# Attention and gated-mixing layer with product-key expert retrieval

A Trainium2 kernel in Tile, and a series of changes to it. Each change is traced through the code, then its result is given.

Five tiles of 128 tokens pass through the layer in two groups, `(0, SAMPLE)` and `(1, 2, 3)`. In `gemm` each pair of weight chunks is loaded into `raw` from the sync queue, ScalarE rounds it into `whi`, VectorE or GpSimd writes the remainder into `wlo`, and TensorE accumulates three products per chunk in a PSUM tile of tag `acc`. Attention, spatial gating and routing are generators in `side`, which `pump` advances between chunks. The first group's experts are fetched row by row with `indirect_dma_start` in `bg`, paced by `tick` and by `after`, while the second group runs all experts as dense products. Semaphores and slots follow from the recorded reads and writes of each tile, and a tile takes its slot at its first write.

## The inputs

The reference program's inputs, by name, type and shape:

~~~text
x_prompt: float32 [1, 512, 2048]
x_sample: float32 [8, 16, 2048]
cache_k_swa: float32 [1, 8, 128, 2, 64]
cache_v_swa: float32 [1, 8, 128, 2, 64]
norm_mix_g: float32 [1, 2048]
w_in: float32 [1, 2048, 7424]
sgu_norm_g: float32 [1, 1024]
sgu_w_s: float32 [1, 8, 128, 128]
sgu_b_s: float32 [1, 8, 128]
attn_sinks: float32 [1, 16]
rel_bias_table: float32 [32, 16]
w_branch_attn: float32 [1, 1024, 2048]
w_branch_sgu: float32 [1, 1024, 2048]
w_out: float32 [1, 2048, 2048]
norm_ffn_g: float32 [1, 2048]
peer_w_query: float32 [1, 2048, 2048]
peer_sub_keys: float32 [1, 8, 2, 128, 128]
peer_expert_u: float32 [1, 16384, 2048]
peer_expert_v: float32 [1, 16384, 2048]
norm_final_g: float32 [2048]
~~~

## The kernel

This version passes the check below.

~~~python
import math
from contextlib import ExitStack
import concourse.bass as bass
import concourse.tile as tile
from concourse import mybir
F32 = mybir.dt.float32
F32R = mybir.dt.float32r
I32 = mybir.dt.int32
U32 = mybir.dt.uint32
AF = mybir.ActivationFunctionType
ALU = mybir.AluOpType
AX = mybir.AxisListType
PSUM = bass.MemoryType.PSUM
DRAM = bass.MemoryType.DRAM
D = 2048
KC = 16
EPS = 1e-6
NB = 14
BLK_Q, BLK_VS, BLK_U, BLK_GA, BLK_GB = 0, 2, 4, 6, 10
NEG = -1e30
SAMPLE = 4
LEAD = 12
RATE_A = 1.35
RATE_Q = 0.6
RATE_W = 1.2
RATE_C = 1.5
RATE_D = 1.5
SQ = 0.6
SW = 1.6
SA = 0.8
S1 = 0.7
N_SLOT = 10
N_EV = 3
N_LOAD = 4
N_STAGE = 6
N_W = 5
D_W = 6
D_RAW = 4
D_STAGE = 5
D_LOAD = 4
N_RAW = 4
N_ACC = 6
ACT_OH = 2
LOWG = -600
PLG = 2
EL = 4
SP = 1.5
SP1 = 1.5
EARLY = 8
RATE_T = 1.5
RATE_B = 1.35
RATE_G = 1.0
PLQ = 2
def body(tc, A, O):
    nc = tc.nc
    with ExitStack() as ctx:
        const = ctx.enter_context(tc.tile_pool(name="const", bufs=1))
        dr = ctx.enter_context(tc.tile_pool(name="dr", bufs=1, space=DRAM))
        mt = ctx.enter_context(tc.tile_pool(name="mt", bufs=12))
        gp = ctx.enter_context(tc.tile_pool(name="gp", bufs=1))
        pa = ctx.enter_context(tc.tile_pool(name="pa", bufs=N_ACC, space=PSUM))
        pm = ctx.enter_context(tc.tile_pool(name="pm", bufs=8 - N_ACC, space=PSUM))
        cfg = dict(s=N_SLOT, e=N_EV, b=N_LOAD, S=N_STAGE, raw=N_RAW, w=N_W)
        work = ExitStack()
        pools = {}
        def open_work(name):
            pools["wk"] = work.enter_context(tc.tile_pool(name="wk" + name, bufs=1, reuse_waits="tile"))
            pools["st"] = work.enter_context(tc.tile_pool(name="st" + name, bufs=1, reuse_waits="tile"))
        open_work("a")
        uid = [0]
        def nm(s):
            uid[0] += 1
            return f"{s}_{uid[0]}"
        def mtile(shape, dt=F32):
            return mt.tile(shape, dt, name=nm("m"), tag="m")
        def slot(shape=(128, 512), dt=F32):
            return pools["wk"].tile(list(shape), dt, name=nm("s"), tag="s", bufs=cfg["s"])
        def stage(shape=(128, 512), dt=F32):
            return pools["wk"].tile(list(shape), dt, name=nm("S"), tag="S", bufs=cfg["S"])
        def evs(shape=(128, 512)):
            return pools["wk"].tile(list(shape), F32, name=nm("e"), tag="e", bufs=cfg["e"])
        def load(src, shape=(128, 512)):
            t = pools["wk"].tile(list(shape), F32, name=nm("b"), tag="b", bufs=cfg["b"])
            nc.sync.dma_start(t, src)
            return t
        def acc():
            return pa.tile([128, 512], F32, name=nm("acc"), tag="acc")
        def misc(shape=(128, 512)):
            return pm.tile(list(shape), F32, name=nm("pm"), tag="pm")
        ident = const.tile([128, 128], F32, name="ident")
        nc.sync.dma_start(ident, A["ident"])
        io128 = const.tile([128, 128], F32, name="io128")
        nc.gpsimd.iota(io128, pattern=[[1, 128]], base=0, channel_multiplier=0,
                       allow_small_or_imprecise_dtypes=True)
        eps = const.tile([128, 1], F32, name="eps")
        nc.vector.memset(eps, EPS)
        io16 = const.tile([128, 16], F32, name="io16")
        nc.gpsimd.iota(io16, pattern=[[1, 16]], base=0, channel_multiplier=0,
                       allow_small_or_imprecise_dtypes=True)
        gmix = const.tile([128, KC], F32, name="gmix")
        nc.sync.dma_start(gmix, A["gmix"])
        kT_all = [slot() for _ in range(2)]
        for kv in range(2):
            nc.vector.memset(kT_all[kv], 0.0)
        v_all = slot((128, 4, 128))
        stats = const.tile([128, 208], F32, name="stats")
        nstat = [0]
        def stat(w=1):
            nstat[0] += w
            assert nstat[0] <= 208
            return stats[:, nstat[0] - w:nstat[0]]
        def rstd(ss, n, name):
            r = stat()
            nc.scalar.activation(r, ss, AF.Sqrt, bias=eps, scale=1.0 / n)
            nc.vector.reciprocal(r, r)
            return r
        def split(hi, lo, src, scale=None, E=None):
            if scale is None:
                mark[0] = nc.scalar.copy(hi, src).ins
                (E or nc.vector).tensor_sub(lo, src, hi.bitcast(F32))
            else:
                nc.scalar.activation(hi, src, AF.Copy, scale=scale)
                nc.vector.scalar_tensor_tensor(lo, src, scale, hi.bitcast(F32),
                                               op0=ALU.mult, op1=ALU.subtract)
        bg = []
        nlo = [0]
        deep = [False]
        pl = [0]
        mark = [None]
        def after(ins):
            if mark[0] is not None:
                tc.add_manual_dep(ins, mark[0].name, mybir.DependencyInfo(
                    mybir.DependencyClass.Sync, mybir.DependencyReason.DATA), reason="pace")
        due = [0.0]
        def tick(n):
            due[0] += n
            while due[0] >= 1.0 and bg:
                due[0] -= 1.0
                while bg:
                    try:
                        with tc.high_priority(offset=LOWG):
                            next(bg[0])
                        break
                    except StopIteration:
                        bg.pop(0)
        side = []
        steps = [S1, 0.0]
        def pump(n=None):
            steps[1] += steps[0] if n is None else n
            while steps[1] >= 1.0:
                steps[1] -= 1.0
                while side:
                    try:
                        next(side[0])
                        break
                    except StopIteration:
                        side.pop(0)
        def drain():
            while side:
                pump(1)
        def gemm(lhs, k0, K, src, evict, ticks=0, width=512):
            n = len(lhs)
            accs = [acc() for _ in range(n)]
            for kc in range(K // 2):
                raw = pools["st"].tile([128, 2, width], F32, name=nm("raw"), tag="raw", bufs=cfg["raw"])
                nc.sync.dma_start(raw, src[:, 2 * kc:2 * kc + 2, :])
                for kk in range(2):
                    k = 2 * kc + kk
                    hi = pools["st"].tile([128, width], F32R, name=nm("whi"), tag="whi", bufs=cfg["w"])
                    lo = pools["st"].tile([128, width], F32R, name=nm("wlo"), tag="wlo", bufs=cfg["w"])
                    nlo[0] += 1
                    m = pl[0]
                    split(hi, lo, raw[:, kk, :], E=nc.gpsimd if m and nlo[0] % m == 0 else None)
                    for i in range(n):
                        xh, xl = lhs[i][0][:, k0 + k, :], lhs[i][1][:, k0 + k, :]
                        o = accs[i][:, 0:width]
                        nc.tensor.matmul(o, xh, hi, start=(k == 0), stop=False)
                        nc.tensor.matmul(o, xh, lo, start=False, stop=False)
                        nc.tensor.matmul(o, xl, hi, start=False, stop=(k == K - 1))
                pump()
                tick(ticks / 2)
            for i in range(n):
                evict(i, accs[i])
        bvd = dr.tile([16, 128, 384], F32, name="bvd")
        def bias_table():
            for _ in range(6):
                yield
            tab = evs((32, 16))
            nc.sync.dma_start(tab, A["table"])
            oh = evs((32, 384))
            nc.sync.dma_start(oh, A["onehot"])
            p = misc()
            nc.tensor.matmul(p[:16, :384], tab, oh, start=True, stop=True)
            bv = evs((16, 384))
            nc.vector.tensor_copy(bv, p[:16, :384])
            for r in range(0, 128, 32):
                nc.sync.dma_start(bvd[:, r:r + 32, :], bv.unsqueeze(1).to_broadcast([16, 32, 384]))
                yield
        def bias_src(g):
            return bass.AP(tensor=bvd.tensor, offset=bvd.offset + g * 128 * 384 + 127,
                           ap=[[383, 128], [8 * 128 * 384, 2], [1, 256]])
        def softmax(S, sink):
            c = const.tile([128, 8], F32, name=nm("c8"), tag="c8", bufs=8)
            mx, nmx, es, sm = c[:, 0:2], c[:, 2:4], c[:, 4:6], c[:, 6:8]
            nc.vector.tensor_reduce(mx, S, axis=AX.X, op=ALU.max)
            nc.vector.tensor_max(mx, mx, sink)
            nc.vector.tensor_scalar_mul(nmx, mx, -1.0)
            nc.vector.tensor_sub(es, sink, mx)
            yield
            nc.scalar.activation(es, es, AF.Exp)
            for kv in range(2):
                nc.scalar.activation(S[:, kv, :], S[:, kv, :], AF.Exp, bias=nmx[:, kv:kv + 1],
                                     accum_out=sm[:, kv:kv + 1])
            yield
            nc.vector.tensor_add(sm, sm, es)
            nc.vector.reciprocal(sm, sm)
            for kv in range(2):
                nc.scalar.activation(S[:, kv, :], S[:, kv, :], AF.Copy, scale=sm[:, kv:kv + 1])
            yield
        def staggered(gens):
            live = []
            gens = list(gens)
            while gens or live:
                for g in list(live):
                    if next(g, 1):
                        live.remove(g)
                if gens:
                    live.append(gens.pop(0))
                    next(live[-1])
                if live:
                    yield
        def att_prompt(ti, qT, sinks, osT):
            nk = 1 if ti == 0 else 2
            c0 = 128 * (2 - nk)
            kn = 128 * nk
            def scores(half, gg, Ss):
                S = stage((128, 2, 256))
                Ss.append(S)
                nc.sync.dma_start(S, bias_src(half * 4 + gg))
                nc.gpsimd.memset(S[0:64, :, 192:256], NEG)
                nc.gpsimd.memset(S[64:128, :, 0:64], NEG)
                ps = misc((128, 2, 256))
                for kv in range(2):
                    nc.tensor.matmul(ps[:, kv, c0:], qT[half][:, gg, :],
                                     kT_all[kv][:, ti * 128 + 128 - kn:ti * 128 + 128],
                                     start=True, stop=True)
                Sv = S[:, :, c0:]
                nc.vector.scalar_tensor_tensor(Sv, ps[:, :, c0:], 0.125, Sv, op0=ALU.mult, op1=ALU.add)
                yield from softmax(Sv, sinks[:, half * 4 + gg, :])
            for half in range(2):
                Ss = []
                yield from staggered(scores(half, gg, Ss) for gg in range(4))
                po = misc()
                for kv in range(2):
                    for kb in range(2 - nk, 2):
                        pt = misc((128, 4, 128))
                        for gg in range(4):
                            nc.tensor.transpose(pt[:, gg, :], Ss[gg][:, kv, kb * 128:kb * 128 + 128], ident)
                        PT = stage()
                        nc.scalar.copy(PT, pt.rearrange("p g t -> p (g t)"))
                        yield
                        nc.tensor.matmul(po[kv * 64:kv * 64 + 64, :],
                                         v_all[:, ti - 1 + kb, kv * 64:kv * 64 + 64], PT,
                                         start=(kb == 2 - nk), stop=(kb == 1))
                pv = po.rearrange("p (g t) -> p g t", g=4)
                split(osT[0][:, half * 4:half * 4 + 4, :], osT[1][:, half * 4:half * 4 + 4, :], pv)
                yield
        def sample_consts(vnat, out):
            vnd = dr.tile([128, 128], F32, name="vnd")
            nc.sync.dma_start(vnd, vnat)
            yield
            kc = mtile([128, 2, 8, 128])
            nc.vector.memset(kc, 0.0)
            for kv in range(2):
                nc.sync.dma_start(kc[kv * 64:kv * 64 + 64, kv], A["kcT"][kv * 64:kv * 64 + 64])
            vc = mtile([128, 8, 128])
            nc.sync.dma_start(vc, A["vc"])
            sk = stat(2)
            nc.sync.dma_start(sk, A["sinks_s"])
            bias = slot((128, 2, 144))
            for kv in range(2):
                nc.sync.dma_start(bias[:, kv, :],
                                  bass.AP(tensor=bvd.tensor, offset=bvd.offset + kv * 8 * 128 * 384 + 127,
                                          ap=[[128 * 384, 8], [383, 16], [1, 144]]))
            vn = mtile([16, 8, 128])
            nc.sync.dma_start(vn, vnd.rearrange("(b t) d -> t b d", b=8))
            out.extend((kc, vc, vn, sk, bias))
            yield
        def att_sample(qT, kTn, C, osT):
            kc, vc, vn, sk, bias = C
            def one(b):
                ps = misc((128, 2, 256))
                qb = stage((128, 8, 16))
                for half in range(2):
                    nc.vector.tensor_copy(qb[:, half * 4:half * 4 + 4, :], qT[half][:, :, b * 16:b * 16 + 16])
                qb2 = qb.rearrange("p g q -> p (g q)")
                for kv in range(2):
                    nc.tensor.matmul(ps[:, kv, 0:128], qb2, kc[:, kv, b, :], start=True, stop=True)
                    nc.tensor.matmul(ps[:, kv, 128:144], qb2, kTn[:, kv, b * 16:b * 16 + 16],
                                     start=True, stop=True)
                S = stage((128, 2, 144))
                nc.vector.scalar_tensor_tensor(S, ps[:, :, 0:144], 0.125, bias, op0=ALU.mult, op1=ALU.add)
                yield from softmax(S, sk)
                pt = misc((128, 4, 128))
                for kv in range(2):
                    nc.tensor.transpose(pt[:, kv, :], S[:, kv, 0:128], ident)
                    nc.tensor.transpose(pt[0:16, 2 + kv, :], S[:, kv, 128:144], ident)
                PT = stage((128, 4, 128))
                nc.scalar.copy(PT[:, 0:2, :], pt[:, 0:2, :])
                nc.scalar.copy(PT[0:16, 2:4, :], pt[0:16, 2:4, :])
                yield
                po = misc()
                for kv in range(2):
                    o = po[kv * 64:kv * 64 + 64, 0:128]
                    nc.tensor.matmul(o, vc[:, b, kv * 64:kv * 64 + 64], PT[:, kv, :], start=True, stop=False)
                    nc.tensor.matmul(o, vn[:, b, kv * 64:kv * 64 + 64], PT[0:16, 2 + kv, :], start=False, stop=True)
                pv = po[:, 0:128].rearrange("p (g q) -> p g q", g=8)
                split(osT[0][:, 0:8, b * 16:b * 16 + 16], osT[1][:, 0:8, b * 16:b * 16 + 16], pv)
            yield from staggered(one(b) for b in range(8))
        def sgu(ti, zd, osT):
            smp = ti == SAMPLE
            vg = []
            ss = stat(3)
            for hf in range(2):
                v = load(zd[hf])
                g = stage()
                nc.scalar.activation(g, v, AF.Gelu_apprx_tanh)
                nc.scalar.activation(v, g, AF.Square, accum_out=ss[:, hf:hf + 1])
                vg.append(g)
            nc.vector.tensor_add(ss[:, 2:3], ss[:, 0:1], ss[:, 1:2])
            r = rstd(ss[:, 2:3], 1024, "rv")
            yield
            bt = stat(8)
            nc.sync.dma_start(bt, A["bs_s" if smp else "bs"])
            for hf in range(2):
                c = slice(hf * 512, hf * 512 + 512)
                v = vg[hf]
                sgb = load(A["sgu_g"][:, c].to_broadcast([128, 512]))
                nc.vector.scalar_tensor_tensor(v, v, r, sgb, op0=ALU.mult, op1=ALU.mult)
                if smp:
                    nc.sync.dma_start(O["new_sgu"][:, c], v)
                if smp:
                    w = stage((128, 4, 128))
                    nc.vector.memset(w, 0.0)
                    for b in range(8):
                        nc.sync.dma_start(w[b * 16:b * 16 + 16, :, b * 16:b * 16 + 16],
                                          A["wsT"][0:16, hf * 4:hf * 4 + 4, 0:16])
                else:
                    w = load(A["wsT"][:, hf * 4:hf * 4 + 4, :], (128, 4, 128))
                nc.gpsimd.affine_select(w, w, pattern=[[0, 4], [1, 128]], base=0,
                                        channel_multiplier=-1, compare_op=ALU.is_ge, fill=0.0)
                u = load(zd[2 + hf])
                nc.scalar.activation(u, u, AF.Gelu_apprx_tanh)
                ps = misc((128, 4, 128))
                for j in range(4):
                    nc.tensor.matmul(ps[:, j, :], w[:, j, :], v[:, j * 128:j * 128 + 128],
                                     start=True, stop=True)
                for j in range(4):
                    cj = slice(j * 128, j * 128 + 128)
                    nc.vector.scalar_tensor_tensor(u[:, cj], ps[:, j, :], bt[:, hf * 4 + j:hf * 4 + j + 1],
                                                   u[:, cj], op0=ALU.add, op1=ALU.mult)
                yield
                pt = misc((128, 4, 128))
                for j in range(4):
                    nc.tensor.transpose(pt[:, j, :], u[:, j * 128:j * 128 + 128], ident)
                split(osT[0][:, hf * 4:hf * 4 + 4, :], osT[1][:, hf * 4:hf * 4 + 4, :], pt)
                yield
        route = {}
        def prep(G, xgT, r1, order):
            for i, c in order:
                if c == 0:
                    xgT.append((mtile([128, KC, 128], F32R), mtile([128, KC, 128], F32R)))
                xh, xl = xgT[i]
                k = slice(4 * c, 4 * c + 4)
                x = stage((128, 4, 128))
                nc.sync.dma_start(x, A["xT"][G[i]][:, k, :])
                (nc.gpsimd if len(G) == 3 else nc.vector).tensor_mul(
                    x, x, gmix[:, k].unsqueeze(2).to_broadcast([128, 4, 128]))
                split(xh[:, k, :], xl[:, k, :], x)
                yield
            for i, ti in enumerate(G):
                s4 = stat(5)
                for c in range(4):
                    xn = load(A["xn"][ti][:, c * 512:c * 512 + 512])
                    nc.scalar.activation(xn, xn, AF.Square, accum_out=s4[:, c:c + 1])
                nc.vector.tensor_reduce(s4[:, 4:5], s4[:, 0:4], axis=AX.X, op=ALU.add)
                r1.append(rstd(s4[:, 4:5], D, "r1"))
                yield
        sinks = const.tile([128, 8, 2], F32, name="sinks")
        nc.sync.dma_start(sinks, A["sinks"])
        def mix(G, xgT, r1, ticks):
            n = len(G)
            half = lambda: (lambda t: (t[:, 0], t[:, 1]))(mtile([128, 2, 8, 128], F32R))
            zd = [[dr.tile([128, 512], F32, name=nm("zd")) for _ in range(4)] for _ in G]
            gd = [[dr.tile([128, 512], F32, name=nm("gd")) for _ in range(4)] for _ in G]
            kTn, C = None, []
            if SAMPLE in G:
                kTn = slot((128, 2, 128))
                nc.vector.memset(kTn, 0.0)
            def ev_kv(i, a):
                while len(r1) < n:
                    pump(1)
                ti = G[i]
                kn = evs((128, 128))
                nc.scalar.activation(kn, a[:, 0:128], AF.Copy, scale=r1[i])
                vt = slot((128, 128)) if ti == SAMPLE else v_all[:, ti, :]
                nc.scalar.activation(vt, a[:, 128:256], AF.Copy, scale=r1[i])
                if ti == 3:
                    nc.sync.dma_start(O["new_k_p"], kn)
                    nc.sync.dma_start(O["new_v_p"], vt)
                if ti == SAMPLE:
                    nc.sync.dma_start(O["new_k_s"], kn)
                    nc.sync.dma_start(O["new_v_s"], vt)
                    side.append(sample_consts(vt, C))
                pt = misc()
                nc.tensor.transpose(pt[:, 0:128], kn, ident)
                for kv in range(2):
                    h = slice(kv * 64, kv * 64 + 64)
                    nc.scalar.copy(kTn[h, kv, :] if ti == SAMPLE else kT_all[kv][h, ti * 128:ti * 128 + 128],
                                   pt[h, 0:128])
            late_ticks, ticks = ticks, (RATE_B if ticks else 0)
            gemm(xgT, 0, KC, A["w_kv"], ev_kv, ticks, width=256)
            qT = [[slot((128, 4, 128)) for _ in range(2)] for _ in G]
            for nb in range(2):
                def ev_q(i, a):
                    qn = evs()
                    nc.scalar.activation(qn, a, AF.Copy, scale=r1[i])
                    pt = misc((128, 4, 128))
                    for j in range(4):
                        nc.tensor.transpose(pt[:, j, :], qn[:, j * 128:j * 128 + 128], ident)
                    nc.scalar.copy(qT[i][nb], pt)
                gemm(xgT, 0, KC, A["w_in"][BLK_Q + nb], ev_q, ticks)
            at = [half() for _ in G]
            for i, ti in enumerate(G):
                if ti == SAMPLE:
                    side.append(att_sample(qT[i], kTn, C, at[i]))
                else:
                    side.append(att_prompt(ti, qT[i], sinks, at[i]))
            for nb in range(4):
                def ev_z(i, a):
                    z = evs()
                    nc.scalar.activation(z, a, AF.Copy, scale=r1[i])
                    nc.sync.dma_start(zd[i][nb], z)
                gemm(xgT, 0, KC, A["w_in"][BLK_VS + nb], ev_z, ticks)
            ticks = late_ticks
            h1 = [stat() for _ in G]
            for i in range(n):
                nc.vector.tensor_scalar_mul(h1[i], r1[i], 0.5)
            for nb in range(4):
                def ev_gb(i, a):
                    z = evs()
                    nc.scalar.activation(z, a, AF.Tanh, scale=h1[i])
                    nc.sync.dma_start(gd[i][nb], z)
                gemm(xgT, 0, KC, A["w_in"][BLK_GB + nb], ev_gb, ticks)
            hs = [mtile([128, D]) for _ in G]
            for nb in range(4):
                cs = slice(nb * 512, nb * 512 + 512)
                def ev_ga(i, a):
                    nc.scalar.activation(hs[i][:, cs], a, AF.Tanh, scale=h1[i])
                gemm(xgT, 0, KC, A["w_in"][BLK_GA + nb], ev_ga, ticks)
            drain()
            sg = [half() for _ in G]
            for i, ti in enumerate(G):
                side.append(sgu(ti, zd[i], sg[i]))
            pace = steps[0]
            steps[0] = SP if n == 3 else SP1
            for nb in range(4):
                cs = slice(nb * 512, nb * 512 + 512)
                def ev_pa(i, a):
                    h = hs[i][:, cs]
                    nc.vector.scalar_tensor_tensor(h, h, 1.0, a, op0=ALU.add, op1=ALU.mult)
                gemm(at, 0, 8, A["w_pa"][nb], ev_pa, ticks)
            drain()
            steps[0] = pace
            if n == 2:
                side.append(first(nextg, EARLY))
            hT = [(mtile([128, KC, 128], F32R), mtile([128, KC, 128], F32R)) for _ in G]
            for nb in range(4):
                cs = slice(nb * 512, nb * 512 + 512)
                def ev_pb(i, a):
                    t = load(gd[i][nb])
                    nc.vector.scalar_tensor_tensor(t, t, 1.0, a, op0=ALU.add, op1=ALU.mult)
                    nc.vector.tensor_add(t, t, hs[i][:, cs])
                    pt = misc((128, 4, 128))
                    for j in range(4):
                        nc.tensor.transpose(pt[:, j, :], t[:, j * 128:j * 128 + 128], ident)
                    s = slice(nb * 4, nb * 4 + 4)
                    split(hT[i][0][:, s, :], hT[i][1][:, s, :], pt, scale=0.5)
                gemm(sg, 0, 8, A["w_pb"][nb], ev_pb, ticks)
            x2T = [(mtile([128, KC, 128], F32R), mtile([128, KC, 128], F32R)) for _ in G]
            x1d = [dr.tile([128, D], F32, name=nm("x1d")) for _ in G]
            xgd = [dr.tile([128, D], F32, name=nm("xgd")) for _ in G]
            s4 = [stat(5) for _ in G]
            for nb in range(4):
                cs = slice(nb * 512, nb * 512 + 512)
                gf = evs()
                nc.sync.dma_start(gf, A["gffn"][:, cs].to_broadcast([128, 512]))
                def ev_o(i, a):
                    t = load(A["xn"][G[i]][:, cs])
                    nc.vector.tensor_add(t, t, a)
                    nc.sync.dma_start(x1d[i][:, cs], t)
                    xg = evs()
                    nc.scalar.activation(xg, t, AF.Square, accum_out=s4[i][:, nb:nb + 1])
                    nc.vector.tensor_mul(xg, t, gf)
                    if n == 2:
                        nc.sync.dma_start(xgd[i][:, cs], xg)
                    pt = misc((128, 4, 128))
                    for j in range(4):
                        nc.tensor.transpose(pt[:, j, :], xg[:, j * 128:j * 128 + 128], ident)
                    s = slice(nb * 4, nb * 4 + 4)
                    split(x2T[i][0][:, s, :], x2T[i][1][:, s, :], pt)
                gemm(hT, 0, KC, A["w_out"][nb], ev_o, ticks)
            r2 = []
            for i in range(n):
                nc.vector.tensor_reduce(s4[i][:, 4:5], s4[i][:, 0:4], axis=AX.X, op=ALU.add)
                r2.append(rstd(s4[i][:, 4:5], D, "r2"))
            return x2T, r2, x1d, xgd
        def query(G, x2T, r2, x1d, xgd, ticks):
            n = len(G)
            R = [top_tiles() for _ in G]
            scs = [mtile([128, 16, 128]) for _ in G]
            if n == 2:
                for i, ti in enumerate(G):
                    route[ti] = ([], const.tile([128, 128], F32, name=nm("g")), r2[i], x1d[i], xgd[i])
                    bg.append(gather_peer(ti))
            for nb in range(4):
                sub = load(A["subT"][:, nb * 4:nb * 4 + 4, :], (128, 4, 128))
                def ev_r(i, a):
                    q = evs()
                    nc.scalar.activation(q, a, AF.Copy, scale=r2[i])
                    pt = misc((128, 4, 128))
                    for j in range(4):
                        nc.tensor.transpose(pt[:, j, :], q[:, j * 128:j * 128 + 128], ident)
                    qt = evs((128, 4, 128))
                    nc.scalar.copy(qt, pt)
                    ps = misc((128, 4, 128))
                    for j in range(4):
                        nc.tensor.matmul(ps[:, j, :], qt[:, j, :], sub[:, j, :], start=True, stop=True)
                    sc = scs[i][:, nb * 4:nb * 4 + 4, :]
                    nc.scalar.copy(sc, ps)
                    side.append(tops(R[i], 2 * nb, sc))
                    if n == 2:
                        side.append(pair_index(R[i], G[i], nb))
                gemm(x2T, 0, KC, A["w_q"][nb], ev_r, ticks)
            def fin():
                for i, ti in enumerate(G):
                    if n == 2:
                        gates(route[ti][1], R[i][2])
                        yield
                    else:
                        yield from routing(R[i], ti)
            side.append(fin())
        def top16(v, ix, s, w):
            t = stage((128, w))
            nc.vector.max(v[:, 0:8], s)
            nc.vector.max_index(ix[:, 0:8], v[:, 0:8], s)
            nc.vector.match_replace(t, v[:, 0:8], s, -3e38)
            nc.vector.max(v[:, 8:16], t)
            nc.vector.max_index(ix[:, 8:16], v[:, 8:16], t)
        def top_tiles():
            v, ix = slot((128, 384)), slot((128, 384), U32)
            return tuple(f(t) for f in (
                lambda t: t[:, 0:256].rearrange("p (h c k) -> p h c k", h=8, c=2),
                lambda t: t[:, 256:384].rearrange("p (h k) -> p h k", h=8)) for t in (v, ix))
        def tops(R, h0, sc):
            sv, si, cv, ci = R
            for h in range(2):
                for p in range(2):
                    top16(sv[:, h0 + h, p, :], si[:, h0 + h, p, :], sc[:, h * 2 + p, :], 128)
                yield
            cand = stage((128, 2, 80))
            v0, v1 = sv[:, h0:h0 + 2, 0, :], sv[:, h0:h0 + 2, 1, :]
            nc.vector.tensor_add(cand[:, :, 0:16], v1, v0[:, :, 0:1].to_broadcast([128, 2, 16]))
            nc.vector.tensor_add(cand[:, :, 16:72].rearrange("p h (a b) -> p h a b", a=7),
                                 v0[:, :, 1:8].unsqueeze(3).to_broadcast([128, 2, 7, 8]),
                                 v1[:, :, 0:8].unsqueeze(2).to_broadcast([128, 2, 7, 8]))
            nc.vector.tensor_add(cand[:, :, 72:80], v0[:, :, 8:16], v1[:, :, 0:1].to_broadcast([128, 2, 8]))
            for h in range(2):
                top16(cv[:, h0 + h, :], ci[:, h0 + h, :], cand[:, h, :], 80)
            yield
        def places(c, out):
            n = c.shape[1]
            u = stage((128, 2, n, 16), U32)
            f = stage((128, 2, n, 16))
            a, b = out[:, 0], out[:, 1]
            nc.vector.tensor_scalar(u[:, 1], c, 8.0, 0.0, op0=ALU.subtract, op1=ALU.max)
            nc.vector.tensor_single_scalar(u[:, 0], u[:, 1], 3, op=ALU.logical_shift_right)
            nc.vector.tensor_single_scalar(u[:, 1], u[:, 1], 7, op=ALU.bitwise_and)
            nc.vector.tensor_copy(out, u)
            nc.vector.tensor_copy(f[:, 0], c)
            nc.vector.scalar_tensor_tensor(f[:, 1], f[:, 0], 72.0, b, op0=ALU.is_ge, op1=ALU.mult)
            nc.vector.tensor_add(a, a, f[:, 1])
            nc.vector.tensor_sub(b, b, f[:, 1])
            nc.vector.tensor_scalar_min(f[:, 1], f[:, 0], 8.0)
            nc.vector.scalar_tensor_tensor(f[:, 1], f[:, 0], 16.0, f[:, 1], op0=ALU.is_lt, op1=ALU.mult)
            nc.vector.tensor_add(b, b, f[:, 1])
        def lookup(o, pos, table):
            t = stage((128, 2, 16, 16))
            nc.vector.tensor_tensor(t, pos.unsqueeze(3).to_broadcast([128, 2, 16, 16]),
                                    io16[:, None, None, :].to_broadcast([128, 2, 16, 16]), op=ALU.is_equal)
            nc.vector.tensor_mul(t, t, table.unsqueeze(2).to_broadcast([128, 2, 16, 16]))
            nc.vector.tensor_reduce(o, t, axis=AX.X, op=ALU.add)
        def pair_index(R, ti, q):
            sv, si, cv, ci = R
            hs = slice(2 * q, 2 * q + 2)
            f = stage((128, 6, 2, 16))
            places(ci[:, hs], f[:, 0:2])
            nc.vector.tensor_copy(f[:, 2:4], si[:, hs].rearrange("p h c k -> p c h k"))
            for p in range(2):
                lookup(f[:, 4 + p], f[:, p], f[:, 2 + p])
            idx = const.tile([128, 32], I32, name=nm("idx"))
            nc.vector.scalar_tensor_tensor(idx.rearrange("p (h k) -> p h k", h=2), f[:, 4], 128.0, f[:, 5],
                                           op0=ALU.mult, op1=ALU.add)
            route[ti][0].append(idx)
            yield
        def gates(g, cv):
            gv = g.rearrange("p (h k) -> p h k", h=8)
            nc.vector.tensor_sub(gv, cv, cv[:, :, 0:1].to_broadcast([128, 8, 16]))
            nc.scalar.activation(g, g, AF.Exp)
            gs = stat(8)
            nc.vector.tensor_reduce(gs, gv, axis=AX.X, op=ALU.add)
            nc.vector.reciprocal(gs, gs)
            nc.vector.tensor_mul(gv, gv, gs.unsqueeze(2).to_broadcast([128, 8, 16]))
        def routing(R, ti):
            sv, si, cv, ci = R
            sif = stage((128, 8, 2, 16))
            nc.vector.tensor_copy(sif, si)
            abf = stage((128, 2, 8, 16))
            ijg = stage((128, 3, 128))
            places(ci, abf)
            for p in range(2):
                o = ijg[:, p, :].rearrange("p (h k) -> p h k", h=8)
                for q in range(4):
                    hs = slice(2 * q, 2 * q + 2)
                    lookup(o[:, hs], abf[:, p, hs], sif[:, hs, p, :])
                    yield
            gates(ijg[:, 2, :], cv)
            side.append(weights(ti, ijg))
            yield
        def finish(ti, y, j):
            ss = stat()
            nc.scalar.activation(j, y, AF.Square, accum_out=ss)
            r = rstd(ss, D, "r3")
            nc.sync.dma_start(j, A["gfin"].to_broadcast([128, D]))
            nc.vector.scalar_tensor_tensor(y, y, r, j, op0=ALU.mult, op1=ALU.mult)
            nc.sync.dma_start(O["y"][ti], y)
        def gather_peer(ti):
            idx, g, r2, x1d, xgd = route[ti]
            def gbuf():
                if deep[0]:
                    return mtile([128, D])
                return gp.tile([128, D], F32, name=nm("gb"), tag="gb", bufs=2)
            xg = gp.tile([128, D], F32, name=nm("xa"), tag="xa", bufs=1)
            nc.sync.dma_start(xg, xgd)
            dots = gp.tile([128, 128], F32, name=nm("dots"), tag="dots")
            def dot(j, t):
                q = nc.vector.scalar_tensor_tensor(t, t, 1.0, xg, op0=ALU.mult, op1=ALU.mult,
                                                   accum_out=dots[:, j:j + 1])
                after(q.ins)
            def acc_v(j, t):
                q = nc.vector.scalar_tensor_tensor(y, t, hw[:, j:j + 1], y, op0=ALU.mult, op1=ALU.add)
                after(q.ins)
            def rows(src, use):
                prev = None
                for j in range(128):
                    while len(idx) * 32 <= j:
                        yield
                    t = gbuf()
                    d = nc.gpsimd.indirect_dma_start(out=t, out_offset=None, in_=src,
                                                     in_offset=bass.IndirectOffsetOnAxis(ap=idx[j // 32][:, j % 32:j % 32 + 1], axis=0))
                    after(d.ins)
                    if prev is not None:
                        use(*prev)
                    prev = (j, t)
                    yield
                use(*prev)
            yield from rows(A["U"], dot)
            hw = gp.tile([128, 128], F32, name=nm("hw"), tag="hw")
            nc.scalar.activation(hw, dots, AF.Gelu_apprx_tanh, scale=r2)
            nc.vector.tensor_mul(hw, hw, g)
            y = gp.tile([128, D], F32, name=nm("xa"), tag="xa", bufs=1)
            nc.sync.dma_start(y, x1d)
            yield from rows(A["V"], acc_v)
            finish(ti, y, gbuf())
        wd = {}
        def weights(ti, ijg):
            wd[ti] = dr.tile([128, 16384], F32, name=nm("wd"))
            pt = misc((128, 4, 128))
            for c in range(3):
                nc.tensor.transpose(pt[:, c, :], ijg[:, c, :], ident)
            tr = stage((128, 4, 128))
            nc.scalar.copy(tr[:, 0:3, :], pt[:, 0:3, :])
            nc.vector.tensor_scalar_mul(tr[:, 3, :], tr[:, 1, :], -1.0)
            for t0 in range(0, 128, 4):
                pw = misc((128, 4, 128))
                for t in range(t0, t0 + 4):
                    if t % 2 == 0:
                        ab = slot((128, 4, 128))
                    a, b = ab[:, t % 2 * 2, :], ab[:, t % 2 * 2 + 1, :]
                    nc.vector.tensor_scalar(a, io128, tr[:, 0, t:t + 1], tr[:, 2, t:t + 1],
                                            op0=ALU.is_equal, op1=ALU.mult)
                    if t % 4 < ACT_OH:
                        nc.scalar.activation(b, io128, AF.Abs, bias=tr[:, 3, t:t + 1])
                        nc.scalar.activation(b, b, AF.Relu, bias=1.0, scale=-1.0)
                    else:
                        nc.vector.tensor_scalar(b, io128, tr[:, 1, t:t + 1], None, op0=ALU.is_equal)
                    nc.tensor.matmul(pw[:, t - t0, :], a, b, start=True, stop=True)
                w = slot((128, 4, 128))
                nc.scalar.copy(w, pw)
                nc.sync.dma_start(wd[ti][t0:t0 + 4, :].rearrange("t (i j) -> i t j", i=128), w)
                yield
        def dense_peer(G, x2T, r2, x1d):
            n = len(G)
            ad = [[dr.tile([128, 512], F32, name=nm("ad")) for _ in G] for _ in range(LEAD)]
            if True:
                y = {}
                HT = {}
                def h_step(s, i, a):
                    b, hf = divmod(s, 2)
                    if (b, i) not in HT:
                        HT[b, i] = mtile([128, 2, 8, 128], F32R)
                    w = load(wd[G[i]][:, s * 512:s * 512 + 512])
                    nc.vector.tensor_mul(w, w, a)
                    yield
                    pt = misc((128, 4, 128))
                    for j in range(4):
                        nc.tensor.transpose(pt[:, j, :], w[:, j * 128:j * 128 + 128], ident)
                    sl = slice(4 * hf, 4 * hf + 4)
                    split(HT[b, i][:, 0, sl, :], HT[b, i][:, 1, sl, :], pt)
                    yield
                def abuf():
                    return stage()
                def U(s, ticks):
                    def ev(i, ps):
                        a = abuf()
                        nc.scalar.activation(a, ps, AF.Gelu_apprx_tanh, scale=r2[i])
                        if s < LEAD:
                            nc.sync.dma_start(ad[s][i], a)
                        else:
                            side.append(h_step(s, i, a))
                    gemm(x2T, 0, KC, A["UT"][s], ev, ticks)
                def late(s):
                    for i in range(n):
                        a = load(ad[s][i])
                        yield from h_step(s, i, a)
                def V(b, nb, ticks):
                    def ev(i, ps):
                        x1 = y.get((i, nb))
                        if b == 0:
                            x1 = load(x1d[i][:, nb * 512:nb * 512 + 512])
                            y[i, nb] = slot()
                        nc.vector.tensor_add(y[i, nb], x1, ps)
                        if b == 15:
                            t = y[i, nb]
                            nc.scalar.activation(stage(), t, AF.Square, accum_out=s4[i][:, nb:nb + 1])
                            if i == 0:
                                gf[nb] = load(A["gfin"][:, nb * 512:nb * 512 + 512].to_broadcast([128, 512]))
                            nc.vector.tensor_mul(t, t, gf[nb])
                    gemm([(HT[b, i][:, 0], HT[b, i][:, 1]) for i in range(n)], 0, 8, A["VP"][b, nb], ev, ticks)
                s4 = [stat(5) for _ in G]
                gf = {}
                steps[0] = SW
                pl[0] = 0
                for s in range(LEAD):
                    if s == LEAD - EL:
                        side.extend([late(0), late(1)])
                    U(s, RATE_W)
                drain()
                pl[0] = 0
                work.close()
                cfg.update(s=12, S=D_STAGE, b=D_LOAD, raw=D_RAW, w=D_W)
                open_work("d")
                steps[0] = 1.0
                for b in range(16):
                    if b < LEAD // 2 - 1:
                        side.append(late(2 * b + 2))
                        side.append(late(2 * b + 3))
                    for nb in range(4):
                        s = 2 * b + 2 + nb // 2
                        if nb % 2 == 0 and LEAD <= s < 32:
                            U(s, RATE_D)
                            deep[0] = s == 31
                        V(b, nb, RATE_T if deep[0] else RATE_C if b < LEAD // 2 - 1 else RATE_D)
                    drain()
                r = []
                for i in range(n):
                    nc.vector.tensor_reduce(s4[i][:, 4:5], s4[i][:, 0:4], axis=AX.X, op=ALU.add)
                    r.append(rstd(s4[i][:, 4:5], D, "r3"))
                for c in range(4):
                    cs = slice(c * 512, c * 512 + 512)
                    for i, ti in enumerate(G):
                        t = y[i, c]
                        if (c * n + i) % 3 == 0:
                            nc.scalar.activation(t, t, AF.Copy, scale=r[i])
                        else:
                            nc.vector.tensor_scalar_mul(t, t, r[i])
                        nc.sync.dma_start(O["y"][ti][:, cs], t)
        G1, G2 = (0, SAMPLE), (1, 2, 3)
        x1a, r1a, x1b, r1b = [], [], [], []
        start = prep(G1, x1a, r1a, [(i, c) for c in range(4) for i in range(2)])
        for _ in range(8):
            next(start)
        side.extend([start, bias_table()])
        nextg = prep(G2, x1b, r1b, [(i, c) for i in range(3) for c in range(4)])
        def first(g, k):
            for _ in range(k):
                next(g)
                yield
        x2T, r2, x1d, xgd = mix(G1, x1a, r1a, 0)
        side.append(first(nextg, 12 - EARLY))
        pl[0] = PLG
        query(G1, x2T, r2, x1d, xgd, RATE_G)
        side.insert(0, nextg)
        steps[0] = SA
        pl[0] = 0
        x2T, r2, x1d, xgd = mix(G2, x1b, r1b, RATE_A)
        steps[0] = SQ
        pl[0] = PLQ
        query(G2, x2T, r2, x1d, xgd, RATE_Q)
        dense_peer(G2, x2T, r2, x1d)
        tick(1000)
        work.close()
def _bucket_onehot():
    import jax.numpy as jnp
    import numpy as np
    rel = jnp.arange(384, dtype=jnp.int32) - 255
    half, max_exact = 16, 8
    ret = jnp.where(rel > 0, half, 0)
    n = jnp.abs(rel)
    nf = jnp.maximum(n, 1).astype(jnp.float32)
    large = max_exact + (jnp.log(nf / max_exact) / math.log(128 / max_exact) * (half - max_exact)).astype(jnp.int32)
    large = jnp.minimum(large, half - 1)
    b = np.asarray(ret + jnp.where(n < max_exact, n, large))
    oh = np.zeros((32, 384), np.float32)
    oh[b, np.arange(384)] = 1.0
    return oh
def _pack(w, nblk=None):
    import numpy as np
    K, N = w.shape
    return np.ascontiguousarray(w.reshape(K // 128, 128, N // 512, 512).transpose(2, 1, 0, 3))
def _layouts(inp):
    import numpy as np
    f = {k: np.asarray(v) for k, v in inp.items()}
    x = np.concatenate([f["x_prompt"].reshape(4, 128, D), f["x_sample"].reshape(1, 128, D)])
    a = {"xn": x, "xT": x.reshape(5, 128, KC, 128).transpose(0, 3, 2, 1)}
    w = f["w_in"][0]
    q, k, v, u, vs, ga, gb = np.split(w, [1024, 1152, 1280, 2304, 3328, 5376], axis=1)
    q = q.reshape(D, 2, 8, 64).transpose(0, 2, 1, 3).reshape(D, 1024)
    a["w_in"] = _pack(np.concatenate([q, vs, u, ga, gb], axis=1))
    a["w_kv"] = np.concatenate([k, v], axis=1).reshape(KC, 128, 256).transpose(1, 0, 2)
    a["w_pa"] = _pack(f["w_branch_attn"][0].reshape(2, 8, 64, D).transpose(1, 0, 2, 3).reshape(1024, D))
    a["w_pb"] = _pack(f["w_branch_sgu"][0])
    a["w_out"] = _pack(f["w_out"][0])
    a["w_q"] = _pack(f["peer_w_query"][0])
    a["subT"] = f["peer_sub_keys"][0].reshape(16, 128, 128).transpose(2, 0, 1)
    a["wsT"] = f["sgu_w_s"][0].transpose(2, 0, 1)
    bs = f["sgu_b_s"][0]
    a["bs"] = bs.T
    a["bs_s"] = np.tile(bs[:, :16].T, (8, 1))
    sk = f["attn_sinks"][0].reshape(2, 8)
    a["sinks"] = np.broadcast_to(sk.T, (128, 8, 2))
    a["sinks_s"] = np.repeat(sk.T, 16, axis=0)
    a["kcT"] = f["cache_k_swa"][0].reshape(8, 128, 128).transpose(2, 0, 1)
    a["vc"] = f["cache_v_swa"][0].reshape(8, 128, 128).transpose(1, 0, 2)
    a["gmix"] = f["norm_mix_g"][0].reshape(KC, 128).T
    a["sgu_g"] = f["sgu_norm_g"]
    a["gffn"] = f["norm_ffn_g"]
    a["gfin"] = f["norm_final_g"].reshape(1, D)
    a["table"] = f["rel_bias_table"]
    a["U"] = f["peer_expert_u"][0]
    a["V"] = f["peer_expert_v"][0]
    a["UT"] = _pack(a["U"].T)
    a["VP"] = a["V"].reshape(16, 8, 128, 4, 512).transpose(0, 3, 2, 1, 4)
    a["ident"] = np.eye(128, dtype=np.float32)
    a["onehot"] = _bucket_onehot()
    return {k: np.ascontiguousarray(v) for k, v in a.items()}
_OUT = {"y": (5, 128, D), "new_k_p": (128, 128), "new_v_p": (128, 128),
        "new_k_s": (128, 128), "new_v_s": (128, 128), "new_sgu": (128, 1024)}
def kernel(**inputs):
    import numpy as np
    import concourse.bacc as bacc
    from concourse.bass_utils import run_bass_kernel_spmd
    a = _layouts(inputs)
    nc = bacc.Bacc("TRN2", target_bir_lowering=False, num_devices=1)
    A = {k: nc.dram_tensor("in_" + k, v.shape, mybir.dt.from_np(v.dtype), kind="ExternalInput").ap()
         for k, v in a.items()}
    O = {k: nc.dram_tensor("out_" + k, s, F32, kind="ExternalOutput").ap() for k, s in _OUT.items()}
    with tile.TileContext(nc) as tc:
        body(tc, A, O)
    r = run_bass_kernel_spmd(nc, [{"in_" + k: v for k, v in a.items()}], core_ids=[0]).results[0]
    y = r["out_y"]
    return (y[:4].reshape(1, 512, D), y[4].reshape(8, 16, D),
            r["out_new_k_p"].reshape(1, 1, 128, 2, 64), r["out_new_v_p"].reshape(1, 1, 128, 2, 64),
            r["out_new_k_s"].reshape(1, 8, 16, 2, 64), r["out_new_v_s"].reshape(1, 8, 16, 2, 64),
            r["out_new_sgu"].reshape(1, 8, 16, 1024))
~~~

## The check

Each version is built for the chip and then run in the instruction-level simulator with its race detector on. The run must end, and the outputs must be finite and agree with the reference within bounds. A version can fail by a data race (a PSUM bank conflict among them), a semaphore race, a deadlock, NaN or inf, wrong values, a read of memory that it has not written, or a refusal by the build. The simulator fills memory that was never written with NaN and refuses most reads of bytes that still belong to an earlier tile. Tile gives a tile its slot at its first write; tiles of one tag take their slots in the order in which the code first writes them, while other ready work may be reordered; a deadlock over slots is found when the kernel is built.

## Change 1, to the kernel above

~~~diff
--- before.py
+++ after.py
@@ -33,8 +33,8 @@
 N_EV = 3
 N_LOAD = 4
 N_STAGE = 6
-N_W = 5
-D_W = 6
+N_W = 3
+D_W = 3
 D_RAW = 4
 D_STAGE = 5
 D_LOAD = 4
@@ -123,7 +123,6 @@
                 nc.vector.scalar_tensor_tensor(lo, src, scale, hi.bitcast(F32),
                                                op0=ALU.mult, op1=ALU.subtract)
         bg = []
-        nlo = [0]
         deep = [False]
         pl = [0]
         mark = [None]
@@ -163,22 +162,27 @@
             accs = [acc() for _ in range(n)]
             for kc in range(K // 2):
                 raw = pools["st"].tile([128, 2, width], F32, name=nm("raw"), tag="raw", bufs=cfg["raw"])
-                nc.sync.dma_start(raw, src[:, 2 * kc:2 * kc + 2, :])
-                for kk in range(2):
-                    k = 2 * kc + kk
-                    hi = pools["st"].tile([128, width], F32R, name=nm("whi"), tag="whi", bufs=cfg["w"])
-                    lo = pools["st"].tile([128, width], F32R, name=nm("wlo"), tag="wlo", bufs=cfg["w"])
-                    nlo[0] += 1
-                    m = pl[0]
-                    split(hi, lo, raw[:, kk, :], E=nc.gpsimd if m and nlo[0] % m == 0 else None)
-                    for i in range(n):
-                        xh, xl = lhs[i][0][:, k0 + k, :], lhs[i][1][:, k0 + k, :]
-                        o = accs[i][:, 0:width]
-                        nc.tensor.matmul(o, xh, hi, start=(k == 0), stop=False)
-                        nc.tensor.matmul(o, xh, lo, start=False, stop=False)
-                        nc.tensor.matmul(o, xl, hi, start=False, stop=(k == K - 1))
-                pump()
-                tick(ticks / 2)
+                nc.sync.dma_start(raw, src[kc])
+                for half in range(1):
+                    hi = pools["st"].tile([128, 2, width], F32R, name=nm("whi"), tag="whi", bufs=cfg["w"])
+                    lo = pools["st"].tile([128, 2, width], F32R, name=nm("wlo"), tag="wlo", bufs=cfg["w"])
+                    w = raw[:, 2 * half:2 * half + 2, :]
+                    mark[0] = nc.scalar.copy(hi, w).ins
+                    if pl[0]:
+                        for kk, E in enumerate((nc.vector, nc.gpsimd)):
+                            E.tensor_sub(lo[:, kk, :], w[:, kk, :], hi[:, kk, :].bitcast(F32))
+                    else:
+                        nc.vector.tensor_sub(lo, w, hi.bitcast(F32))
+                    for kk in range(2):
+                        k = 2 * kc + 2 * half + kk
+                        for i in range(n):
+                            xh, xl = lhs[i][0][:, k0 + k, :], lhs[i][1][:, k0 + k, :]
+                            o = accs[i][:, 0:width]
+                            nc.tensor.matmul(o, xh, hi[:, kk, :], start=(k == 0), stop=False)
+                            nc.tensor.matmul(o, xh, lo[:, kk, :], start=False, stop=False)
+                            nc.tensor.matmul(o, xl, hi[:, kk, :], start=False, stop=(k == K - 1))
+                    pump()
+                    tick(ticks / 2)
             for i in range(n):
                 evict(i, accs[i])
         bvd = dr.tile([16, 128, 384], F32, name="bvd")
@@ -834,10 +838,12 @@
     oh = np.zeros((32, 384), np.float32)
     oh[b, np.arange(384)] = 1.0
     return oh
-def _pack(w, nblk=None):
+KQ = 2
+def _pack(w, width=512):
     import numpy as np
     K, N = w.shape
-    return np.ascontiguousarray(w.reshape(K // 128, 128, N // 512, 512).transpose(2, 1, 0, 3))
+    w = w.reshape(K // (128 * KQ), KQ, 128, N // width, width)
+    return np.ascontiguousarray(w.transpose(3, 0, 2, 1, 4))
 def _layouts(inp):
     import numpy as np
     f = {k: np.asarray(v) for k, v in inp.items()}
@@ -847,7 +853,7 @@
     q, k, v, u, vs, ga, gb = np.split(w, [1024, 1152, 1280, 2304, 3328, 5376], axis=1)
     q = q.reshape(D, 2, 8, 64).transpose(0, 2, 1, 3).reshape(D, 1024)
     a["w_in"] = _pack(np.concatenate([q, vs, u, ga, gb], axis=1))
-    a["w_kv"] = np.concatenate([k, v], axis=1).reshape(KC, 128, 256).transpose(1, 0, 2)
+    a["w_kv"] = _pack(np.concatenate([k, v], axis=1), 256)[0]
     a["w_pa"] = _pack(f["w_branch_attn"][0].reshape(2, 8, 64, D).transpose(1, 0, 2, 3).reshape(1024, D))
     a["w_pb"] = _pack(f["w_branch_sgu"][0])
     a["w_out"] = _pack(f["w_out"][0])
@@ -870,7 +876,7 @@
     a["U"] = f["peer_expert_u"][0]
     a["V"] = f["peer_expert_v"][0]
     a["UT"] = _pack(a["U"].T)
-    a["VP"] = a["V"].reshape(16, 8, 128, 4, 512).transpose(0, 3, 2, 1, 4)
+    a["VP"] = a["V"].reshape(16, 8 // KQ, KQ, 128, 4, 512).transpose(0, 4, 1, 3, 2, 5)
     a["ident"] = np.eye(128, dtype=np.float32)
     a["onehot"] = _bucket_onehot()
     return {k: np.ascontiguousarray(v) for k, v in a.items()}
@@ -881,7 +887,8 @@
     import concourse.bacc as bacc
     from concourse.bass_utils import run_bass_kernel_spmd
     a = _layouts(inputs)
-    nc = bacc.Bacc("TRN2", target_bir_lowering=False, num_devices=1)
+    nc = bacc.Bacc("TRN2", target_bir_lowering=False, num_devices=1,
+                   dynamic_dma_scratch_size=8192)
     A = {k: nc.dram_tensor("in_" + k, v.shape, mybir.dt.from_np(v.dtype), kind="ExternalInput").ap()
          for k, v in a.items()}
     O = {k: nc.dram_tensor("out_" + k, s, F32, kind="ExternalOutput").ap() for k, s in _OUT.items()}
~~~

The change stores weights with each pair of K chunks contiguous, makes `whi` and `wlo` two chunks wide with three buffers each, and halves the DMA scratch. Two things are to be checked: whether every array passed to `gemm` yields the same `k` rows through `src[kc]`, and whether the `st` pool with its wider `whi` and `wlo` tiles fits SBUF beside the other pools.

The new `_pack` reshapes `w` to (K / 256, 2, 128, N / width, width), and `transpose(3, 0, 2, 1, 4)` orders it block, pair, partition, chunk, column. Once the block is picked, `src[kc]` is [128, 2, width] with row 256·kc + 128·kk + p, which is chunk `k` = 2·kc + kk, the index used on `lhs`. `w_kv` is one block of 256 columns with eight pairs. `w_pa` and `w_pb` have 1024 rows, so four pairs for a `K` of 8. `VP` after `[b, nb]` is also four pairs of [128, 2, 512]. Every source yields the right rows.

`mt` takes 12 × 8 = 96 KiB, `gp` 25, `const` about 4.3 and `wk` 20 + 6 + 8 + 12 = 46. `st` takes 16 for `raw` and 3 × 4 = 12 each for `whi` and `wlo`, 40 in all. The sum is 211.3 KiB. The Trainium skill's page "SBUF — State Buffer" gives 224 KiB active, and a scratch of 8 leaves 216. After `open_work("d")` no `e` tile is made, so `wk` takes 42 beside 40. Both phases fit. All readers of a pair's `whi` and `wlo` are emitted before the next pair creates its tiles, so three slots of each suffice. At most two `gb` and twelve `m` tiles have a gather in flight, and 14 × 288 descriptors of 16 bytes are 64,512 bytes, inside the 32 × 8192 bytes of the smaller scratch.

Verdict: it passes the check.

Result: the version passed the check.

## Change 2, to the kernel above

~~~diff
--- before.py
+++ after.py
@@ -661,7 +661,7 @@
                 q = nc.vector.scalar_tensor_tensor(y, t, hw[:, j:j + 1], y, op0=ALU.mult, op1=ALU.add)
                 after(q.ins)
             def rows(src, use):
-                prev = None
+                held = []
                 for j in range(128):
                     while len(idx) * 32 <= j:
                         yield
@@ -669,11 +669,12 @@
                     d = nc.gpsimd.indirect_dma_start(out=t, out_offset=None, in_=src,
                                                      in_offset=bass.IndirectOffsetOnAxis(ap=idx[j // 32][:, j % 32:j % 32 + 1], axis=0))
                     after(d.ins)
-                    if prev is not None:
-                        use(*prev)
-                    prev = (j, t)
+                    held.append((j, t))
+                    if len(held) == 3:
+                        use(*held.pop(0))
                     yield
-                use(*prev)
+                for p in held:
+                    use(*p)
             yield from rows(A["U"], dot)
             hw = gp.tile([128, 128], F32, name=nm("hw"), tag="hw")
             nc.scalar.activation(hw, dots, AF.Gelu_apprx_tanh, scale=r2)
@@ -881,7 +882,8 @@
     import concourse.bacc as bacc
     from concourse.bass_utils import run_bass_kernel_spmd
     a = _layouts(inputs)
-    nc = bacc.Bacc("TRN2", target_bir_lowering=False, num_devices=1)
+    nc = bacc.Bacc("TRN2", target_bir_lowering=False, num_devices=1,
+                   dynamic_dma_scratch_size=8192)
     A = {k: nc.dram_tensor("in_" + k, v.shape, mybir.dt.from_np(v.dtype), kind="ExternalInput").ap()
          for k, v in a.items()}
     O = {k: nc.dram_tensor("out_" + k, s, F32, kind="ExternalOutput").ap() for k, s in _OUT.items()}
~~~

The change lets `rows` hold up to three gathered tiles before using the oldest, and sets the DMA scratch size to 8192. Two things are to be checked: whether the third gather can obtain one of the two `gb` slots when its first write precedes the oldest tile's `use` in the code, and whether the held tail is consumed before `dots` or `y` is read.

Tag `gb` has two slots, and `rows` now writes tile j + 2 in the code before `use` of tile j. That gather waits for tile j's slot, whose only accessors are gather j and `use` j. The `use` runs on VectorE and needs tile j, `xg` or `hw` and `y`, and the copy in `mark[0]`; for `acc_v` it also follows `use` j − 1. None of these comes from gather j + 2. First writes within a tag keep code order, but `use` j is not one, so it is ready work that can be placed ahead of the waiting gather. It frees the slot, and no edge returns. Once `deep[0]` is set after `U(31)`, tiles come from tag `m`, where the six `x2T` slots are finished with.

After j = 127 the loop has popped tile 125, and `held` contains 126 and 127. `for p in held` emits both uses before `rows` returns. All 128 columns of `dots` are therefore written ahead of the activation into `hw`, and all 128 rows are added to `y` ahead of `finish`. The slots allow at most 14 gathers in flight, and 14 × 288 descriptors of 16 bytes are 64,512 bytes, inside the 32 × 8192 bytes of the smaller scratch.

Verdict: it passes the check.

Result: the version passed the check.

## Change 3, to the kernel above

~~~diff
--- before.py
+++ after.py
@@ -649,7 +649,7 @@
             def gbuf():
                 if deep[0]:
                     return mtile([128, D])
-                return gp.tile([128, D], F32, name=nm("gb"), tag="gb", bufs=2)
+                return gp.tile([128, D], F32, name=nm("gb"), tag="gb", bufs=3)
             xg = gp.tile([128, D], F32, name=nm("xa"), tag="xa", bufs=1)
             nc.sync.dma_start(xg, xgd)
             dots = gp.tile([128, 128], F32, name=nm("dots"), tag="dots")
~~~

The change raises the buffer count of tag `gb` in pool `gp` from two to three. Two things are to be checked: whether `gp` with a third [128, 2048] F32 slot fits SBUF beside `mt`, `const`, `wk`, `st` and the default DMA scratch, and whether each gathered `gb` tile is read by its `use` before its slot is written again.

Every `gb` tile is [128, 2048] F32, 8 KiB per partition. With three of them `gp` holds 24 KiB, plus 8 for `xa` and 1 for `dots` and `hw`, 33 in all. `mt` holds twelve 8 KiB slots, 96. The first `wk` pool has 2 KiB slots: ten `s`, three `e`, four `b` and six `S`, 46 KiB. `const` takes over 4. These come to more than 179 KiB. The Trainium skill's page "SBUF — State Buffer" gives about 208 KiB usable beside the default 16 KiB scratch, so less than 29 remains.

`st` is opened last by `open_work("a")`. It needs 16 KiB for four `raw` tiles and 10 each for five `whi` and five `wlo` tiles, 36 in all. Even without `const`, 96 + 33 + 46 + 36 = 211 exceeds 208, so the pool cannot be placed.

In `rows`, `use(*prev)` for tile j is emitted right after gather j + 1, and the slot's next gather comes later. Reuse is therefore ordered, but the build ends at the allocation of `st`.

Verdict: the build refuses it.

Result: the version was refused by the build.

~~~text
ValueError: Not enough space for pool "sta" with 36 kb per partition, max_allocated=0 in MemoryType.SB. There was 28.5625 kb per partition left
  Pool allocated at kernel.py:68
  line 889, in kernel: body(tc, A, O)
  line 56, in body: with ExitStack() as ctx:
~~~

## Change 4, to the kernel above

~~~diff
--- before.py
+++ after.py
@@ -649,7 +649,7 @@
             def gbuf():
                 if deep[0]:
                     return mtile([128, D])
-                return gp.tile([128, D], F32, name=nm("gb"), tag="gb", bufs=2)
+                return gp.tile([128, D], F32, name=nm("gb"), tag="gb", bufs=3)
             xg = gp.tile([128, D], F32, name=nm("xa"), tag="xa", bufs=1)
             nc.sync.dma_start(xg, xgd)
             dots = gp.tile([128, 128], F32, name=nm("dots"), tag="dots")
@@ -881,7 +881,8 @@
     import concourse.bacc as bacc
     from concourse.bass_utils import run_bass_kernel_spmd
     a = _layouts(inputs)
-    nc = bacc.Bacc("TRN2", target_bir_lowering=False, num_devices=1)
+    nc = bacc.Bacc("TRN2", target_bir_lowering=False, num_devices=1,
+                   dynamic_dma_scratch_size=8192)
     A = {k: nc.dram_tensor("in_" + k, v.shape, mybir.dt.from_np(v.dtype), kind="ExternalInput").ap()
          for k, v in a.items()}
     O = {k: nc.dram_tensor("out_" + k, s, F32, kind="ExternalOutput").ap() for k, s in _OUT.items()}
~~~

The change gives tag `gb` a third buffer and sets `dynamic_dma_scratch_size` to 8192. Two things are to be checked: whether the SBUF pools, with the third `gb` slot, fit in the space left beside the smaller scratch, and whether the descriptors of each `indirect_dma_start` in `rows` fit in a scratch of that size.

With three `gb` tiles `gp` takes 24 + 8 + 1 = 33 KiB. `mt` takes 96, `const` about 4.3, `wk` 20 + 6 + 8 + 12 = 46 and `st` 16 + 10 + 10 = 36. The sum is 215.3 KiB, and 224 less a scratch of 8 leaves 216. After `open_work("d")` no `evs` call remains, so `wk` takes 24 + 10 + 8 = 42 and `st` 16 + 12 + 12 = 40. Their 82 KiB equals 46 + 36, so both phases fit.

Each `indirect_dma_start` moves 128 rows of 8 KiB, 1 MiB to 128 partitions. The Trainium skill's page "DMA: Bandwidth & Descriptors" counts nine read and nine write descriptors on each of 16 engines for that size. That makes 288 of 16 bytes, 4608 bytes, held in rings across 32 partitions. Slots bound the gathers in flight: three `gb` and twelve `m` tiles give 15 × 4608 = 69,120 bytes, against 32 × 8192 = 262,144. All other DMAs are issued through `nc.sync`, which puts no descriptors in these rings. The descriptors fit.

Verdict: it passes the check.

Result: the version passed the check.

## Change 5, to the kernel above

~~~diff
--- before.py
+++ after.py
@@ -847,7 +847,7 @@
     q, k, v, u, vs, ga, gb = np.split(w, [1024, 1152, 1280, 2304, 3328, 5376], axis=1)
     q = q.reshape(D, 2, 8, 64).transpose(0, 2, 1, 3).reshape(D, 1024)
     a["w_in"] = _pack(np.concatenate([q, vs, u, ga, gb], axis=1))
-    a["w_kv"] = np.concatenate([k, v], axis=1).reshape(KC, 128, 256).transpose(1, 0, 2)
+    a["w_kv"] = _pack(np.concatenate([k, v], axis=1), 256)[0]
     a["w_pa"] = _pack(f["w_branch_attn"][0].reshape(2, 8, 64, D).transpose(1, 0, 2, 3).reshape(1024, D))
     a["w_pb"] = _pack(f["w_branch_sgu"][0])
     a["w_out"] = _pack(f["w_out"][0])
~~~

The change builds `w_kv` by taking the first block of `_pack` called with second argument 256, in place of an explicit reshape and transpose. Two things are to be checked: whether `_pack` as defined here can block a matrix of 256 columns, and whether the resulting `w_kv` has the axis order that `src[:, 2 * kc:2 * kc + 2, :]` in `gemm` reads.

`_pack(w, nblk=None)` takes a second argument but never reads it; the block width in its body is the literal 512. `k` and `v` are columns 1024 to 1152 and 1152 to 1280 of `w`, 128 each, so the concatenated matrix is 2048 by 256. `N // 512` is then 256 // 512 = 0, and the target of `w.reshape(K // 128, 128, N // 512, 512)` has a zero extent and no elements. The source has 2048 × 256 elements, so NumPy cannot perform the reshape. The call just before it, for `w_in`, has 7168 columns and divides into 14 blocks, so `w_kv` is where the function first meets a width below 512.

`gemm` reads partition, chunk, column, and `transpose(2, 1, 0, 3)` orders block, partition, chunk, column, so the axis order after `[0]` is the one wanted. That point is never reached. `_layouts` runs first in `kernel`, ahead of `bacc.Bacc` and `body`, so the build stops before any instruction exists.

Verdict: the build refuses it.

Result: the version was refused by the build.

~~~text
ValueError: cannot reshape array of size 524288 into shape (16,128,0,512)
  line 883, in kernel: a = _layouts(inputs)
  line 850, in _layouts: a["w_kv"] = _pack(np.concatenate([k, v], axis=1), 256)[0]
  line 840, in _pack: return np.ascontiguousarray(w.reshape(K // 128, 128, N // 512, 512).transpose(2, 1, 0, 3))
~~~
